# A change to a kernel

A Trainium2 kernel in raw Bass. Each change is traced through the code before it is run; then its result is given, and at the end why.

## The inputs

From the reference program:

~~~python
D_MODEL = 1024
BATCH = 1
SEQ = 512
DEPTH = 2
DEC_BATCH = 8
DEC_SEQ = 4
PAST_LEN = 2048
PAGE_SIZE = 128
HEAD_DIM = 64
NSA_W = D_MODEL // 2
GM_W = D_MODEL // 4
POOL_W = D_MODEL // 4
MIX_W = NSA_W + GM_W + POOL_W
N_HEADS = NSA_W // HEAD_DIM
N_KV_HEADS = 2
GROUP = N_HEADS // N_KV_HEADS
CMP_STRIDE = 16
CMP_LEN = 2 * CMP_STRIDE
CMP_HID = HEAD_DIM
SLC_BLOCK = 64
SLC_TOPK = 16
WINDOW = 512
WIN_QB = 128
SLC_QC = 32
FORCE_SCORE = 1.0e4
ROPE_THETA = 10000.0
SCALE = HEAD_DIM ** -0.5
GM_HEADS = GM_W // HEAD_DIM
GM_CHUNK = 128
POOL_GROUPS = 4
POOL_GW = POOL_W // POOL_GROUPS
POOL_WINDOWS = (2, 4, 8, 16)
POOL_HIST = max(POOL_WINDOWS) - 1
D_FF = 256 * ((8 * D_MODEL // 3 + 255) // 256)
ALPHA = (2 * DEPTH) ** 0.25
BETA = (8 * DEPTH) ** -0.25
LN_EPS = 1e-5
Q_W = N_HEADS * HEAD_DIM
KV_W = 2 * N_KV_HEADS * HEAD_DIM
GATE_W = 3 * N_HEADS
N_IN = SPLITS[-1] + POOL_W
kernel_name = 'nsa_gmlp_pool_hybrid_step'
~~~

The reference program's inputs, by name, type and shape:

~~~text
x_prompt: float32 [1, 512, 1024]
x_sample: float32 [8, 4, 1024]
cache_kv_cmp: float32 [2, 160, 128, 2, 2, 64]
cache_kv_slc: float32 [2, 160, 128, 2, 2, 64]
state_kv_win: float32 [2, 8, 512, 2, 2, 64]
state_pool: float32 [2, 8, 15, 256]
page_table: int32 [8, 16]
ln_g: float32 [2, 3, 1024]
ln_b: float32 [2, 3, 1024]
ffn_w_in: float32 [2, 2, 1024, 5632]
ffn_w_out: float32 [2, 2, 2816, 1024]
w_in: float32 [2, 1024, 2072]
w_o: float32 [2, 1024, 1024]
cmp_pe: float32 [2, 2, 32, 64]
cmp_w1: float32 [2, 2, 32, 64, 64]
cmp_w2: float32 [2, 2, 64, 64]
gm_ln_g: float32 [2, 256]
gm_ln_b: float32 [2, 256]
gm_ws: float32 [2, 4, 128, 128]
gm_b: float32 [2, 4, 128]
pool_w: float32 [2, 4, 64, 64]
pool_scale: float32 [2, 256]
~~~

## The kernel

This version passes the check below. Parts that the changes do not touch are left out, as marked.

~~~python
import numpy as np
import concourse.bass as bass
from concourse import mybir
from contextlib import ExitStack
F32 = mybir.dt.float32
FR = mybir.dt.float32r
BF16 = mybir.dt.bfloat16
I32 = mybir.dt.int32
ACT = mybir.ActivationFunctionType
ALU = mybir.AluOpType
X = mybir.AxisListType.X
ds = bass.ds
# ... lines 13 to 18 left out
KD, KF = D // P, DFF // P
# ... lines 20 to 49 left out
NWI, NWO, NCR = 50, 22, 18
# ... lines 51 to 69 left out
def at(l, per_layer, n):
    return l * per_layer + n
def step(l, steps, name):
    return at(l, len(steps), steps.index(name) + 1)
def build(nc, x_in, wi, wo, cmp_t, slc_k, slc_v, win_k, win_v, win_rows, hist_rows, table, par, consts, tri,
# ... lines 75 to 77 left out
    sem = lambda n: ctx.enter_context(nc.semaphore(n))
    with ctx:
# ... lines 80 to 85 left out
        R = M[:, 0:N_R]
# ... lines 87 to 139 left out
        slc_p = R[:, 0:2 * NSLC].rearrange("p (a n) -> p a n", a=2)
        cmp_p = Z[:, 0:256].rearrange("p (a n) -> p a n", a=2)
        cmp_pT = Z[0:NC_S, 256:512].rearrange("p (a n) -> p a n", a=2)
        blocks = Z[:, 512:576].rearrange("p (a n) -> p a n", a=2)
        imp, sel, ranks = Z[0:64, 576:608], Z[0:64, 608:640], Z[0:64, 640:670]
        slc_mask = Z[:, 672:736].rearrange("p (a n) -> p a n", a=2)
        o_rows = Z[:, 736:992].rearrange("p (a n) -> p a n", a=2)
        gate24 = Z[:, 992:1040].rearrange("p (a n) -> p a n", a=2)
        gates3 = Z[:, 1040:1046].rearrange("p (a b) -> p a b", a=2)
        neg_max = Z[:, 1046:1052].rearrange("p (b a) -> p b a", b=3)
        row_sum = Z[:, 1052:1058].rearrange("p (b a) -> p b a", b=3)
        row_w = Z[:, 1058:1064].rearrange("p (b a) -> p b a", b=3)
        greater = Z[0:64, 1088:1988].rearrange("p (j i) -> p j i", i=30)
        win_pT = Z[:, 2048:3072].rearrange("p (a c n) -> p a c n", a=2, c=NW)
        new_pT = H[0:NS, 5 * PJW:5 * PJW + 512].rearrange("p (b a n) -> p b a n", b=2, a=2)
        den, nmx = sm[:, 0:64], sm[:, 64:128]
        w8 = sm[:, 128:136]
        s2 = sm[:, 136:144]
        row_max = sm[:, 190:192]
        gst = sm[:, 144:174].rearrange("p (t s) -> p t s", t=5)
        gmv = sm[:, 174:184].rearrange("p (t s) -> p t s", t=5)
        grs = sm[:, 184:189]
        pooled = Z[:, 0:2 * T].rearrange("p (a t) -> p a t", a=2)
        pad = Z[:, 0:P - NS]
        def cst(n, rows=P):
            a, w = CONST[n]
            return C[0:rows, a:a + w]
        def prm(n, rows=P):
            a, w = PAR[n]
            return PR[0:rows, a:a + w]
        ident = cst("ident")
        ones = cst("ones")
        cos = cst("cos").rearrange("p (t d) -> p t d", t=5)
        sin = cst("sin").rearrange("p (t d) -> p t d", t=5)
        lnp = prm("ln").rearrange("p (s a k) -> p s a k", s=3, a=2)
        w1 = WI[:, 0, :, :]
        group_of = WI[:, 1, 0, :].rearrange("p (a n) -> p a n", a=2)
        rows_of_group, rows_of_token = WI[0:64, 1, 1:3, :], WI[0:NS, 1, 3:5, :]
        w2 = prm("w2", HD).rearrange("p (c d) -> p c d", c=2)
        x_loaded, x_late, par_loaded, tab_loaded = sem("x_loaded"), sem("x_late"), sem("par_loaded"), sem("tab_loaded")
        con_loaded = sem("con_loaded")
        wi_full = [sem("wi_full0"), sem("wi_full1")]
        wo_full = [sem("wo_full0"), sem("wo_full1")]
        cr_full = [sem("cr_full0"), sem("cr_full1")]
        cr_late = [sem("cr_late0"), sem("cr_late1")]
        wi_done, wo_done, cr_freed = sem("wi_done"), sem("wo_done"), sem("cr_freed")
        sil_ready, gu_freed = sem("sil_ready"), sem("gu_freed")
        y_ready, y_added, sq_ready = sem("y_ready"), sem("y_added"), sem("sq_ready")
        sums_ready, stats_ready, var_ready, std_ready = (sem("sums_ready"), sem("stats_ready"), sem("var_ready"),
                                                         sem("std_ready"))
        xn_ready, x_ready = sem("xn_ready"), sem("x_ready")
        pj_ready, pj_freed, acts_done = sem("pj_ready"), sem("pj_freed"), sem("acts_done")
        rope_ready, gvar_ready, gstd_ready, gv_ready = (sem("rope_ready"), sem("gvar_ready"), sem("gstd_ready"),
                                                        sem("gv_ready"))
        tr_ready, tr_freed = sem("tr_ready"), sem("tr_freed")
        pe_ready, peb_ready = sem("pe_ready"), sem("peb_ready")
        cm_ready, cm_freed, hp_ready, hid_ready = sem("cm_ready"), sem("cm_freed"), sem("hp_ready"), sem("hid_ready")
        w2_ready, kc_ready = sem("w2_ready"), sem("kc_ready")
        sm_pe, sm_dve, sm_act, sm_toact = sem("sm_pe"), sem("sm_dve"), sem("sm_act"), sem("sm_toact")
        sk_ready, sk_freed = sem("sk_ready"), sem("sk_freed")
        cp_pe, cp_dve = sem("cp_pe"), sem("cp_dve")
        sc_ready, nm_ready, p_ready, pt_ready = sem("sc_ready"), sem("nm_ready"), sem("p_ready"), sem("pt_ready")
        weighted = sem("weighted")
        ptc_ready, pv_done, o_freed = sem("ptc_ready"), sem("pv_done"), sem("o_freed")
        gm_ready, gm_done = sem("gm_ready"), sem("gm_done")
        pd_ready, pd_done, pl_ready, pl_done = sem("pd_ready"), sem("pd_done"), sem("pl_ready"), sem("pl_done")
        ct_ready, ct_done = sem("ct_ready"), sem("ct_done")
        stored, out_stored = sem("stored"), sem("out_stored")
        set_up = sem("set_up")
        wi_rounded, wi_split = sem("wi_rounded"), sem("wi_split")
        wo_rounded, wo_split = sem("wo_rounded"), sem("wo_split")
        wm_rounded, wm_split = sem("wm_rounded"), sem("wm_split")
# ... lines 212 to 217 stand in the diff
            eng.sem_inc(waited, 1)
        block = ctx.enter_context(nc.Block())
        @block.sync
        def _(sp):
            def load_wi(l, s, p):
                sp.wait_ge(wi_done, at(l, NWI, s + 1))
                sp.dma_start(WI[:, p, :, :], wi[ds(l * NWI + s, 1), :, :].rearrange("o p (k n) -> p (o k) n", k=16)
                             ).then_inc(wi_full[p], 16)
            def load_wo(l, s, p):
                sp.wait_ge(wo_done, at(l, NWO, s + 1))
                sp.dma_start(WO[:, p, :], wo[ds(l * NWO + s, 1), :, :].rearrange("o p n -> p (o n)")
                             ).then_inc(wo_full[p], 16)
            def ffn_in(l, bi, first):
                with sp.Fori(first, KF // 2) as i:
                    for p in range(2):
                        load_wi(l, bi + 2 * i + p, p)
            def ffn_out(l, bo):
                with sp.Fori(0, KD // 2) as i:
                    for p in range(2):
                        load_wo(l, bo + 2 * i + p, p)
            def load_pages(l, first, n, src, p, width):
                with sp.Fori(0, n // LOT) as g:
                    pages = nc.values_load_multi_w_load_instructions(
                        pt_sb[0:1, ds(first + LOT * g, LOT)], engines=[mybir.EngineType.SP],
                        min_val=0, max_val=NPHYS - 1)[1]
                    for j, page in enumerate(pages):
                        sp.dma_start(CR[:, p, ds((LOT * g + j) * width, width)],
                                     src[ds(l * NPHYS + page, 1), :, :].rearrange("o p n -> p (o n)")
                                     ).then_inc(cr_full[p], 16)
            def load_half(l, a, h, src):
                with sp.Fori(0, 2) as j:
                    pages = nc.values_load_multi_w_load_instructions(
                        pt_sb[0:1, ds(4 * NPG * a + NPG * j + LOT * h, LOT)], engines=[mybir.EngineType.SP],
                        min_val=0, max_val=NPHYS - 1)[1]
                    for n, page in enumerate(pages):
                        sp.dma_start(CR[:, h, ds((LOT * j + n) * P, P)],
                                     src[ds(l * NPHYS + page, 1), :, :].rearrange("o p n -> p (o n)")
                                     ).then_inc(cr_full[h], 16)
            sp.dma_start(x[:, :, 0:TH], x_in[:, :, 0:TH]).then_inc(x_loaded, 16)
            load_wi(0, 0, 0)
            sp.dma_start(x[:, :, TH:T], x_in[:, :, TH:T]).then_inc(x_late, 16)
            load_wi(0, 1, 1)
            sp.dma_start(pt_sb[:, :], table).then_inc(tab_loaded, 16)
            sp.dma_start(C[:, :], consts).then_inc(con_loaded, 16)
            sp.dma_start(TRI[:, :, :], tri).then_inc(con_loaded, 16)
            sp.wait_ge(tab_loaded, 16)
            own(sp)
            with sp.Fori(0, DEPTH) as l:
                ffn_in(l, 0, 1)
                load_wi(l, KF, 0)
                sp.wait_ge(wi_done, at(l, NWI, KF + 2))
                sp.dma_start(WI[:, 1, 0:5, :], wi[ds(l * NWI + KF + 1, 1), :, 0:640].rearrange("o p (k n) -> p (o k) n", k=5)
                             ).then_inc(wi_full[1], 16)
                sp.wait_ge(wi_done, at(l, NWI, KF + 2))
                own(sp)
                with sp.Fori(0, B // 2) as i:
                    for p in range(2):
                        b = 2 * i + p
                        load_wo(l, b, p)
                        sp.wait_ge(cr_freed, at(l, NCR, b + 1))
                        own(sp)
                        load_pages(l, b * NPG, NPG, cmp_t, p, 256)
                with sp.Fori(0, NCH // 2) as i:
                    for p in range(2):
                        load_wo(l, KD + 2 * i + p, p)
                sp.wait_ge(wo_done, at(l, NWO, KD + NCH + 2))
                own(sp)
                def load_groups(first, src):
                    with sp.Fori(0, 2) as a:
                        for h in range(2):
                            sp.wait_ge(cr_freed, at(l, NCR, first + 1 + 2 * a + h))
                            own(sp)
# ... lines 290 to 301 left out
                for p in range(2):
                    load_wi(l, NWI + p, p)
# ... lines 304 to 308 left out
            sp.wait_ge(wi_full[1], 16 * at(DEPTH, NWI // 2, 1))
        @block.gpsimd
        def _(pool):
# ... lines 312 to 314 left out
            pool.drain()
            nc.gpsimd.tensor_tensor(xs_flat[:, 2 * KD * T:2 * KD * T + P - NS], pad, pad, ALU.subtract)
            pool.drain().then_inc(set_up, 1)
# ... lines 318 to 333 left out
            pool.wait_ge(tab_loaded, 16)
            own(pool)
            with pool.Fori(0, DEPTH) as l:
                pool.wait_ge(x_ready, at(l, NX, 1))
                own(pool)
                pool.dma_start(PR[:, :], par[ds(l, 1), :, :].rearrange("o p n -> p (o n)")).then_inc(par_loaded, 16)
                with pool.Fori(0, NCH // 2 - 1) as i:
                    for p in range(2):
                        low_wo(at(l, NCH + KD, p + 3) + 2 * i, p)
                pool.wait_ge(pj_freed, at(l, 30, 30 + 5))
                own(pool)
                pool.wait_ge(wo_done, at(l, NWO, KD + NCH + 2))
                own(pool)
                lw = lambda t, n: t[ds(l, 1)].rearrange(n)
                pool.dma_start(lw(o_pool_p, "o s n -> (o s) n"), pj[P - 15:P, NT - 1, C_P:C_P + 256]).then_inc(stored, 16)
                load_groups(l, B, slc_k, 0)
                ops = lw(o_pool_s, "o b s n -> (o b) s n")
                pool.dma_start(ops[:, 0:11, :], lw(hist_rows, "o b s n -> (o b) s n")[:, 4:15, :]).then_inc(stored, 16)
                pool.dma_start(lw(o_pool_s, "o b s n -> (o b) s n")[:, 11:15, :],
                               pj[0:NS, NT, C_P:C_P + 256]).then_inc(stored, 16)
                ows = lw(o_win_s, "o b s n -> (o b) s n")
                pool.dma_start(ows[:, 0:508, :], lw(win_rows, "o b s n -> (o b) s n")[:, 4:512, :]).then_inc(stored, 16)
                pool.wait_ge(rope_ready, at(l, 5, 5))
                own(pool)
                for i, (op, os) in enumerate(((o_cmp_p, o_cmp_s), (o_slc_p, o_slc_s), (o_win_p, None))):
                    c0 = C_KV + 256 * i
                    pool.dma_start(op[ds(l, 1)].rearrange("o (t p) n -> p (o t) n", p=P),
                                   pj[:, 0:NT, c0:c0 + 256]).then_inc(stored, 16)
                    if os is not None:
                        pool.dma_start(lw(os, "o s n -> (o s) n"), pj[0:NS, NT, c0:c0 + 256]).then_inc(stored, 16)
                    else:
                        pool.dma_start(ows[:, 508:512, :], pj[0:NS, NT, c0:c0 + 256]).then_inc(stored, 16)
                pool.wait_ge(gv_ready, at(l, 1, 1))
                own(pool)
                pool.dma_start(lw(o_gv, "o s n -> (o s) n"), pj[0:NS, NT, C_V:C_V + 256]).then_inc(stored, 16)
                load_groups(l, B, slc_k, 1)
                for a in range(2):
                    load_groups(l, B + 6, slc_v, a)
                for n in range(4):
                    pool.wait_ge(wm_rounded, at(l, 4, n + 1))
                    nc.gpsimd.tensor_tensor(wi_lo[:, n % 2, :, :], WI[:, n % 2, :, :],
                                            wm_hi[:, n % 2, :, :].bitcast(F32), ALU.subtract).then_inc(wm_split, 1)
                with pool.Fori(0, KD // 2) as i:
                    for p in range(2):
                        low_wo(at(l, NCH + KD, NCH + p + 1) + 2 * i, p)
            pool.wait_ge(stored, 16 * 11 * DEPTH)
        @block.tensor
        def _(pe):
            def mm(out, lhsT, rhs, start, stop):
                return nc.tensor.matmul(out, lhsT, rhs, start=start, stop=stop, skip_group_check=True)
            def three(out, ws, xk, first, last):
                for n, (i, j) in enumerate(((0, 0), (0, 1), (1, 0))):
                    r = mm(out, ws[i], xk[j], first and n == 0, last and n == 2)
                return r
            def half(l, p, a, ws, x_at=None, between=None):
                for k in range(KD):
                    if x_at is not None:
                        pe.wait_ge(x_split, at(l, NX, x_at + KD * a + k + 1))
                    for side in range(2):
                        last = three(PS[:, 4 * p + 2 * side + a, 0:TH], [w[:, 8 * side + k, :] for w in ws],
                                     [xs[:, part, k, a * TH:(a + 1) * TH] for part in range(2)],
                                     k == 0, k == KD - 1)
                    if between and k == 1:
                        between()
                return last
            w_first = [wi_first, wi_lo[:, 0, :, :]]
            def first_half(l, f, x_at, between=None):
                pe.wait_ge(first_split, at(l, 2, f + 1))
                pe.wait_ge(gu_freed, at(l, 44, 22 * f + 1))
                own(pe)
                half(l, 0, 0, w_first, x_at, between)
            def ffn_in(l, f, x_at):
                def item(n, p):
# ... lines 407 to 427 stand in the diff
            def ffn_out_3(l, bo):
                y0 = Y_AT[2]
                def products(p, k, a):
                    n = (k >= KH[0]) + (k >= KH[1])
                    hi = h_hi[n][:, k - (0, KH[0], KH[1])[n], :]
                    return three(PS[:, 2 * p + a, 0:TH],
                                 [w[:, k * P:(k + 1) * P] for w in (wo_hi[p], wo_lo[:, p, :])],
                                 [hi[:, a * TH:(a + 1) * TH], h_lo[:, k, a * TH:(a + 1) * TH]],
                                 k == 0, k == KF - 1)
                def begin(i, p):
                    pe.wait_ge(wo_split, at(l, NCH + KD - 2, NCH - 2 + p + 1) + 2 * i)
                    pe.wait_ge(y_added, at(l, NY, y0 + p + 1) + 2 * i)
                    own(pe)
                def item(i, p, first=False):
                    begin(i, p)
                    for k in range(KF):
                        if first and k % 2 == 0:
                            pe.wait_ge(h_split, at(l, KF // 2, k // 2 + 1))
                        for a in range(2):
                            last = products(p, k, a)
                    last.then_inc(wo_done, 1)
                def last_pair():
                    for a in range(2):
                        for p in range(2):
                            if a == 0:
                                begin(KD // 2 - 1, p)
                            for k in range(KF):
                                last = products(p, k, a)
                                if (a, p, k) == (1, 0, 4):
                                    ln_stats(l, 2, 0)
                            last.then_inc(half_ready, 1)
                    pe.drain().then_inc(wo_done, 2)
                item(0, 0, True)
                item(0, 1)
                with pe.Fori(1, KD // 2 - 1) as i:
                    for p in range(2):
                        item(i, p)
                last_pair()
            def ffn_out(l, f, bo, beside):
                y0 = Y_AT[0]
                pe.wait_ge(gu_freed, at(l, 44, 22 * (f + 1) + 2))
                own(pe)
                def product(p, k, a):
                    return mm(PS[:, 2 * p + a, 0:TH], WO[:, p, k * P:(k + 1) * P],
                              h[:, k, a * TH:(a + 1) * TH], k == 0, k == KF - 1)
                def begin(i, p):
                    pe.wait_ge(wo_full[p], 16 * (at(l, NWO // 2, bo // 2 + 1) + i))
                    pe.wait_ge(y_added, at(l, NY, y0 + p + 1) + 2 * i)
                    own(pe)
                def item(i, p, first=False):
                    begin(i, p)
                    if not first:
                        beside(i, p, 0)
                    for k in range(KF):
                        for a in range(2):
                            last = product(p, k, a)
                    last.then_inc(wo_done, 1)
                    if first:
                        beside(i, p, 0)
                    beside(i, p, 1)
                def last_item(i, p):
                    begin(i, p)
                    beside(i, p, 0)
                    for a in range(2):
                        for k in range(KF):
                            last = product(p, k, a)
                            if (a, k) == (1, 2):
                                ln_stats(l, 0, 0)
                        last.then_inc(half_ready, 1)
                        if a == 0:
                            beside(i, p, 1)
                    pe.drain().then_inc(wo_done, 1)
                item(0, 0, True)
# ... lines 501 to 510 left out
            def project(l):
# ... lines 512 to 516 left out
                def chunk(i, p, first=False):
# ... lines 518 to 526 left out
                    pe.drain().then_inc(wo_done, 1)
# ... lines 528 to 539 left out
                pe.drain().then_inc(wo_done, 1)
# ... lines 541 to 594 left out
            def compress_pe(l):
                pe.wait_ge(wi_full[0], 16 * at(l, NWI // 2, KF // 2 + 1))
# ... lines 597 to 606 left out
            def compress_beside(l):
                def beside(i, p, after):
# ... lines 609 to 617 left out
                    if not after:
                        pe.drain().then_inc(cr_freed, 1)
# ... lines 620 to 639 left out
            def cmp_outputs(l):
                pe.wait_ge(sm_dve, step(l, DVE_STEPS, "cmp_columns"))
                pe.wait_ge(wi_full[1], 16 * at(l, NWI // 2, KF // 2 + 1))
# ... lines 643 to 663 left out
            def win_scores(l):
# ... lines 665 to 676 left out
                pe.drain().then_inc(cr_freed, 1)
# ... lines 678 to 687 left out
            def win_values(l):
# ... lines 689 to 700 left out
                pe.drain().then_inc(cr_freed, 1)
            def slc_scores(l, n):
# ... lines 703 to 715 left out
                pe.drain().then_inc(cr_freed, 1)
# ... lines 717 to 731 left out
            def slc_values(l, n):
# ... lines 733 to 746 left out
                pe.drain().then_inc(cr_freed, 1)
# ... lines 748 to 753 left out
            def give_back(l):
                pe.wait_ge(sm_dve, step(l, DVE_STEPS, "outputs_taken"))
                pe.wait_ge(o_freed, at(l, 16, 16))
                pe.drain().then_inc(wi_done, 2)
# ... lines 758 to 876 left out
            def mixer_out(l):
# ... lines 878 to 883 left out
                for n in range(KD // 2 - 1):
                    pe.wait_ge(wm_split, at(l, 4, n + 1))
                    for q in range(2):
                        begin(n, q)
                        for k in range(KD):
                            if n == 0 and q == 0:
                                pe.wait_ge(cat_split, at(l, KD, k + 1))
                            for a in range(2):
                                last = products(n, q, k, a)
                        last.then_inc(y_ready, 1)
                    pe.drain().then_inc(wi_done, 1)
                n = KD // 2 - 1
                pe.wait_ge(wm_split, at(l, 4, n + 1))
                for a in range(2):
                    for q in range(2):
                        if a == 0:
                            begin(n, q)
                        for k in range(KD):
                            last = products(n, q, k, a)
                            if (a, q, k) == (1, 0, 3):
                                ln_stats(l, 1, 0)
                        last.then_inc(half_ready, 1)
                pe.drain().then_inc(wi_done, 1)
            pe.sem_inc(wi_done, 2)
            pe.sem_inc(w2_ready, 2)
            pe.sem_inc(wo_done, 2)
            pe.sem_inc(cr_freed, 2)
            first_half(0, 0, 0)
            with pe.Fori(0, DEPTH) as l:
                ffn_in(l, 0, 0)
                pe.wait_ge(con_loaded, 32)
                pe.wait_ge(set_up, 1)
                own(pe)
                compress_pe(l)
                ffn_out(l, 0, 0, compress_beside(l))
                project(l)
                rows_to_cols(l)
                compress_prompt(l)
                prompt_compressed(l)
                pieces = {
                    AT["keys_1"]: lambda: slc_scores(l, 1), AT["cmp_scores"]: lambda: cmp_scores(l),
                    AT["keys_2"]: lambda: slc_scores(l, 2), AT["cmp_turn"]: lambda: cmp_turn(l),
                    AT["cmp_outputs"]: lambda: cmp_outputs(l), AT["importance"]: lambda: importance(l),
                    AT["keys_3"]: lambda: slc_scores(l, 3), AT["spread_selection"]: lambda: spread_selection(l),
                    AT["win_scores"]: lambda: win_scores(l), AT["win_turn"]: lambda: win_turn(l),
                    AT["win_values"]: lambda: win_values(l),
                    AT["slc_turn_0"]: lambda: slc_turn(l, 0), AT["slc_turn_0"] + 1: lambda: slc_turn(l, 1),
                    AT["slc_turn_0"] + 2: lambda: slc_turn(l, 2), AT["slc_turn_0"] + 3: lambda: slc_turn(l, 3),
                    AT["slc_turn_0"] + 4: lambda: new_turn(l),
                    AT["slc_values_0"]: lambda: slc_values(l, 0), AT["slc_values_1"]: lambda: slc_values(l, 1),
                    AT["slc_turn_1"]: lambda: slc_turn(l, 4), AT["slc_turn_1"] + 1: lambda: slc_turn(l, 5),
                    AT["slc_turn_1"] + 2: lambda: slc_turn(l, 6), AT["slc_turn_1"] + 3: lambda: slc_turn(l, 7),
                    AT["slc_values_2"]: lambda: slc_values(l, 2), AT["slc_values_3"]: lambda: slc_values(l, 3),
                    AT["turn_outputs"]: lambda: turn_outputs(l)}
                prompt_attention(l, pieces)
                give_back(l)
                gating(l)
                pooling(l)
                turn_rows(l)
                mixer_out(l)
                first_half(l, 1, 4 * KD, lambda: ln_stats(l, 1, 1))
                ffn_in(l, 1, 4 * KD)
                ffn_out_3(l, KD + NCH)
                first_half(l, 2, 6 * KD, lambda: ln_stats(l, 2, 1))
        @block.scalar
        def _(act):
            def af(out, in_, func, **kw):
                return nc.scalar.activation(out, in_, func, **kw)
            def round_wi(l, bi, p, i):
                act.wait_ge(wi_full[p], 16 * (at(l, NWI // 2, bi // 2 + 1) + i))
                af(wi_hi[:, p, :, :], WI[:, p, :, :], ACT.Copy).then_inc(wi_rounded, 1)
            def round_wo(l, bo, p, i):
                act.wait_ge(wo_full[p], 16 * (at(l, NWO // 2, bo // 2 + 1) + i))
                af(wo_hi[p][:, :], WO[:, p, :], ACT.Copy).then_inc(wo_rounded, 1)
            def round_first(l, bi):
                act.wait_ge(wi_full[0], 16 * at(l, NWI // 2, bi // 2 + 1))
# ... lines 960 to 966 stand in the diff
                    for p in range(2):
                        silu(i, p)
                        round_wi(l, bi, p, i + 1)
                silu(KF // 2 - 1, 0)
# ... lines 971 to 976 stand in the diff
                    af(h_hi[0][:, ds(2 * i, 2), :], h[:, ds(2 * i, 2), :], ACT.Copy).then_inc(h_rounded, 1)
                round_wo(l, KD + NCH, 1, 0)
                for j in range(2):
                    k = KH[0] + 2 * j
                    act.wait_ge(gu_freed, at(l, 44, KF + k + 2 + 2))
                    af(h_hi[1][:, 2 * j:2 * j + 2, :], h[:, k:k + 2, :], ACT.Copy).then_inc(h_rounded, 1)
                act.wait_ge(gu_freed, at(l, 44, 2 * KF + 2))
                af(h_hi[2][:, :, :], h[:, KH[1]:KF, :], ACT.Copy).then_inc(h_rounded, 1)
            def round_wm(l, n):
                act.wait_ge(wi_full[n % 2], 16 * at(l, NWI // 2, (KF + 2) // 2 + 1 + n // 2))
                af(wm_hi[:, n % 2, :, :], WI[:, n % 2, :, :], ACT.Copy).then_inc(wm_rounded, 1)
            def mixer_out(l):
                for k in range(KD):
                    act.wait_ge(ct_done, at(l, 3, min(max(k - 2, 1), 3)))
                    af(xs[:, 0, k, :], cat[:, k, :], ACT.Copy).then_inc(cat_rounded, 1)
                round_wm(l, 1)
                for k in range(KD - 2):
                    act.wait_ge(y_added, at(l, NY, Y_AT[1] + k + 3))
                    af(sq, x[:, k, :], ACT.Square).then_inc(sq_ready, 1)
                    if k in (1, 3):
                        round_wm(l, k // 2 + 2)
            def square_half(l, s, n, k, a):
                act.wait_ge(y_added, at(l, NY, Y_AT[s] + n + 3))
                af(sq[:, a * TH:(a + 1) * TH], x[:, k, a * TH:(a + 1) * TH], ACT.Square).then_inc(sq_ready, 1)
            def squares_3(l):
                with act.Fori(0, KD // 2 - 1) as i:
                    for p in range(2):
                        act.wait_ge(y_added, at(l, NY, Y_AT[2] + p + 3) + 2 * i)
                        af(sq, x[:, ds(2 * i + p, 1), :].rearrange("p o t -> p (o t)"), ACT.Square).then_inc(sq_ready, 1)
                        round_wo(l, KD + NCH, p, i + 1)
            def squares(l, beside):
                def square(i, p):
                    beside(i, p)
                    act.wait_ge(y_added, at(l, NY, Y_AT[0] + p + 3) + 2 * i)
                    af(sq, x[:, ds(2 * i + p, 1), :].rearrange("p o t -> p (o t)"), ACT.Square).then_inc(sq_ready, 1)
                with act.Fori(0, KD // 2 - 1) as i:
                    for p in range(2):
                        square(i, p)
                square(KD // 2 - 1, 0)
                beside(KD // 2 - 1, 1)
            def deviation(l, s, a):
                act.wait_ge(var_ready, at(l, 6, 2 * s + a + 1))
                r = rs[:, a * TH:(a + 1) * TH]
                af(r, r, ACT.Sqrt, bias=cst("eps")).then_inc(std_ready, 1)
                act.wait_ge(par_loaded, 16 * at(l, 1, 1))
            def rounded(l, s, a, k):
                act.wait_ge(xn_ready, at(l, NX, 2 * KD * s + KD * a + k + 1))
                sl = slice(a * TH, (a + 1) * TH)
                af(xs[:, 0, k, sl], x[:, k, sl], ACT.Identity, bias=lnp[:, s, 1, k:k + 1]).then_inc(hi_ready, 1)
            def shifted(l, s, a, k):
                act.wait_ge(x_split, at(l, NX, 2 * KD * (s + 1) + KD * a + k + 1))
                xk = x[:, k, a * TH:(a + 1) * TH]
                af(xk, xk, ACT.Identity, bias=lnp[:, s, 1, k:k + 1]).then_inc(x_ready, 1)
            def ln(l, s):
                chunks = (KD - 1,) if s == 0 else (KD - 2, KD - 1)
                def squares_of(a, n):
                    square_half(l, s, KD - len(chunks) + a * len(chunks) + n, chunks[n], a)
                if s == 0:
                    round_wo(l, KD, 0, 0)
                for n in range(len(chunks)):
                    squares_of(0, n)
                if s == 1:
                    round_first(l, KF + 6)
                deviation(l, s, 0)
                for k in range(KD):
                    rounded(l, s, 0, k)
                    if k == 1 and s == 2:
                        act.wait_ge(half_ready, at(l, NHF, HF_AT[2] + 3))
                        own(act)
                        round_first(l, NWI)
                    if k in (1, 3) and s == 1:
                        squares_of(1, k // 2)
                    if k == 3 and s == 0 or k == 5 and s == 2:
# ... lines 1050 to 1054 left out
                if s == 2:
                    squares_of(1, 1)
                    round_wi(l, NWI, 1, 0)
# ... lines 1058 to 1068 left out
            def project(l):
# ... lines 1070 to 1081 left out
                act.drain()
# ... lines 1083 to 1092 left out
            def compress_pe(l):
                act.wait_ge(pe_ready, at(l, 1, 1))
                af(peb[:, :], PS[0:HD, 7, 0:2], ACT.Copy)
                act.drain().then_inc(peb_ready, 1)
# ... lines 1097 to 1153 left out
                        act.wait_ge(nm_ready, at(l, 64, u + 1))
                        if u >= 3:
                            act.wait_ge(pt_ready, at(l, 64, u - 2))
                        af(pbuf[:, u % 3, 0:n], PS[:, u % 2, 0:n], ACT.Exp, bias=nmx[:, u:u + 1], scale=SCALE,
                           accum_out=den[:, u:u + 1]).then_inc(p_ready, 1)
                    if u in pieces:
                        pieces[u]()
            def pooling(l):
                for g in range(4):
                    if g == 1:
                        round_wm(l, 0)
                    act.wait_ge(pl_ready, at(l, 4, g + 1))
                    for a in range(2):
                        last = af(cat[g % 2 * HD:g % 2 * HD + HD, 6 + g // 2, a * TH:(a + 1) * TH],
                                  PS[0:HD, (7, 4)[a], 0:TH], ACT.Copy, scale=prm("ps", HD)[:, g:g + 1])
                    last.then_inc(pl_done, 1)
                act.drain()
            act.sem_inc(hid_ready, 1)
            act.sem_inc(x_ready, 1)
            act.sem_inc(sk_freed, 2)
            for a in range(2):
                act.wait_ge((x_loaded, x_late)[a], 16)
                for k in range(KD):
                    sl = slice(a * TH, (a + 1) * TH)
                    af(xs[:, 0, k, sl], x[:, k, sl], ACT.Copy).then_inc(hi_ready, 1)
                if a == 0:
                    round_first(0, 0)
            round_wi(0, 0, 1, 0)
            with act.Fori(0, DEPTH) as l:
                ffn_in(l, 0, 0)
                compress_pe(l)
                squares(l, compress_beside(l))
                ln(l, 0)
                project(l)
                act.wait_ge(gvar_ready, at(l, 1, 1))
                act.wait_ge(con_loaded, 32)
                af(grs, gmv[:, :, 1], ACT.Sqrt, bias=cst("eps")).then_inc(gstd_ready, 1)
                for v in range(2):
                    gelu(at(l, 18, 16), v, NC_P)
                prompt_compressed(l)
                pieces = {
                    AT["keys_1"] + 1: lambda: key_scores(l, 1), AT["cmp_softmax"]: lambda: cmp_exp(l),
                    AT["keys_2"] + 1: lambda: key_scores(l, 2), AT["keys_3"] + 1: lambda: key_scores(l, 3),
                    AT["win_exp"]: lambda: win_exp(l), AT["slc_exp_0"]: lambda: slc_exp(l, 0),
                    AT["slc_exp_1"]: lambda: slc_exp(l, 1), AT["win_columns"] + 2: lambda: win_columns(l),
                    AT["slc_turn_0"] + 1: lambda: slc_columns(l, 0), AT["slc_turn_0"] + 2: lambda: slc_columns(l, 1),
                    AT["slc_turn_0"] + 3: lambda: slc_columns(l, 2), AT["slc_turn_0"] + 4: lambda: slc_columns(l, 3),
                    AT["slc_turn_0"] + 5: lambda: new_columns(l),
                    AT["slc_turn_1"] + 1: lambda: slc_columns(l, 4), AT["slc_turn_1"] + 2: lambda: slc_columns(l, 5),
                    AT["slc_turn_1"] + 3: lambda: slc_columns(l, 6), AT["slc_turn_1"] + 4: lambda: slc_columns(l, 7)}
                prompt_attention(l, pieces)
                pooling(l)
                mixer_out(l)
                ln(l, 1)
                ffn_in(l, 1, KF + 6)
                round_h(l)
                squares_3(l)
                ln(l, 2)
        @block.vector
        def _(dve):
            V = nc.vector
            def settle():
                dve.drain()
            def tt(out, a, b, op):
                return V.tensor_tensor(out, a, b, op)
            def low_first(n):
                dve.wait_ge(wi_rounded, n)
                tt(wi_lo[:, 0, :, :], WI[:, 0, :, :], wi_first[:, :, :].bitcast(F32), ALU.subtract)\
                    .then_inc(first_split, 1)
            def low_wi(l, f, n, p):
                dve.wait_ge(wi_rounded, at(l, 2 * KF, KF * f + 1) + n)
                tt(wi_lo[:, p, :, :], WI[:, p, :, :], wi_hi[:, p, :, :].bitcast(F32), ALU.subtract)\
                    .then_inc(wi_split, 1)
# ... lines 1227 to 1232 stand in the diff
                with dve.Fori(0, KF // 2 - 1) as i:
                    for p in range(2):
                        product(i, p)
                        low_wi(l, f, 2 * i + p + 2, p)
                for p in range(2):
                    product(KF // 2 - 1, p)
            def low_h(l):
                with dve.Fori(0, KH[0] // 2) as i:
                    dve.wait_ge(h_rounded, at(l, KF // 2, 1) + i)
                    tt(h_lo[:, ds(2 * i, 2), :], h[:, ds(2 * i, 2), :], h_hi[0][:, ds(2 * i, 2), :].bitcast(F32),
                       ALU.subtract).then_inc(h_split, 1)
                for n, k in ((1, KH[0]), (1, KH[0] + 2), (2, KH[1])):
                    dve.wait_ge(h_rounded, at(l, KF // 2, k // 2 + 1))
                    o = k - KH[n - 1]
                    tt(h_lo[:, k:k + 2, :], h[:, k:k + 2, :], h_hi[n][:, o:o + 2, :].bitcast(F32), ALU.subtract)\
                        .then_inc(h_split, 1)
            def add_y(l, s, beside=None):
                V.memset(ysum, 0.0)
                V.memset(qsum, 0.0)
                settle()
                dve.wait_ge(x_ready, at(l, NX, 2 * KD * s + 1))
                own(dve)
                def whole(i, p):
                    if beside:
                        beside(i, p, 0)
                    if s == 1:
                        dve.wait_ge(y_ready, at(l, KD - 2, p + 1) + 2 * i)
                    else:
                        dve.wait_ge(wo_done, at(l, NWO, (KD + NCH) * (s // 2) + p + 3) + 2 * i)
                    xk = x[:, ds(2 * i + p, 1), :].rearrange("p o t -> p (o t)")
                    V.scalar_tensor_tensor(xk.rearrange("p (a t) -> p a t", a=2),
                                           xk.rearrange("p (a t) -> p a t", a=2), ALPHA,
                                           PS[:, 2 * p:2 * p + 2, 0:TH], ALU.mult, ALU.add)
                    dve.drain().then_inc(y_added, 1)
                    tt(ysum, ysum, xk, ALU.add)
                    dve.wait_ge(sq_ready, at(l, NY, Y_AT[s] + p + 1) + 2 * i)
                    tt(qsum, qsum, sq, ALU.add)
                    if beside:
                        beside(i, p, 1)
                    settle()
                with dve.Fori(0, KD // 2 - 1) as i:
                    for p in range(2):
                        whole(i, p)
                if s == 0:
                    whole(KD // 2 - 1, 0)
                    beside(KD // 2 - 1, 1, 0)
            def add_half(l, s, a, n, after=None):
                sl = slice(a * TH, (a + 1) * TH)
                chunks = (KD - 1,) if s == 0 else (KD - 2, KD - 1)
                k, m = chunks[n], a * len(chunks) + n
                dve.wait_ge(half_ready, at(l, NHF, HF_AT[s] + m + 1))
                V.scalar_tensor_tensor(x[:, k, sl], x[:, k, sl], ALPHA, PS[:, 2 * (k % 2) + a, 0:TH], ALU.mult, ALU.add)
                dve.drain().then_inc(y_added, 1)
                tt(ysum[:, sl], ysum[:, sl], x[:, k, sl], ALU.add)
                if after:
                    after()
                dve.wait_ge(sq_ready, at(l, NY, Y_AT[s] + KD - len(chunks) + m + 1))
                tt(qsum[:, sl], qsum[:, sl], sq[:, sl], ALU.add)
                if n == len(chunks) - 1:
                    dve.drain().then_inc(sums_ready, 1)
                else:
                    settle()
            def variance(l, s, a):
                sl = slice(a * TH, (a + 1) * TH)
                m, r = mu[:, sl], rs[:, sl]
                dve.wait_ge(stats_ready, at(l, 12, 4 * s + 2 * a + 1))
                V.tensor_scalar(m, PS[:, 4 + a, 0:TH], 1.0 / D, None, ALU.mult)
                settle()
                tt(r, m, m, ALU.mult)
                settle()
                dve.wait_ge(stats_ready, at(l, 12, 4 * s + 2 * a + 2))
                V.scalar_tensor_tensor(r, PS[:, 6 + a, 0:TH], 1.0 / D, r, ALU.mult, ALU.subtract).then_inc(var_ready, 1)
            def normalise(l, s, a, beside):
# ... lines 1306 to 1437 left out
            def hidden_sum(base, v, n, pages):
# ... lines 1439 to 1448 left out
                dve.drain().then_inc(cm_freed, 1)
# ... lines 1450 to 1483 left out
            def add_rows(br):
# ... lines 1485 to 1487 left out
                dve.drain().then_inc(sm_dve, 1)
            def cmp_maxima(l):
# ... lines 1490 to 1492 left out
                dve.drain().then_inc(sm_toact, 1)
# ... lines 1494 to 1502 left out
            def cmp_take(l):
# ... lines 1504 to 1512 left out
                dve.drain().then_inc(sm_dve, 1)
# ... lines 1514 to 1534 left out
            def mask(l):
# ... lines 1536 to 1538 left out
                dve.drain().then_inc(sm_dve, 1)
            def win_rows(l):
# ... lines 1541 to 1547 left out
                dve.drain().then_inc(sm_dve, 1)
                for a in range(2):
                    maxima_of(l, win_p[:, a, :], 1, a)
                dve.drain().then_inc(sm_toact, 1)
# ... lines 1552 to 1556 left out
            def slc_rows(l, a):
# ... lines 1558 to 1563 left out
                dve.drain().then_inc(sm_toact, 1)
# ... lines 1565 to 1569 left out
            def take_outputs(l):
# ... lines 1571 to 1576 left out
                dve.drain().then_inc(sm_dve, 1)
# ... lines 1578 to 1620 left out
            def prompt_attention(l, pieces):
# ... lines 1622 to 1637 left out
                def take(i):
# ... lines 1639 to 1644 left out
                    dve.drain().then_inc(o_freed, 1)
# ... lines 1646 to 1669 left out
            def pooling(l):
                for g in range(4):
# ... lines 1672 to 1677 left out
                    dve.drain().then_inc(pd_done, 1)
            def turn_rows(l):
                dve.drain().then_inc(ct_done, 1)
                for k in range(2):
# ... lines 1682 to 1684 left out
                    dve.drain().then_inc(ct_done, 1)
# ... lines 1686 to 1784 left out
def kernel(**inputs):
# ... lines 1786 to 1793 left out
    wi = np.zeros((L, NWI, P, 16, P), f)
# ... lines 1795 to 1801 left out
    wi = wi.reshape(L * NWI, P, 2048)
# ... lines 1803 to 1864 left out
~~~

## The check

Each version is built for the chip and then run in the instruction-level simulator with its race detector on. The run must end, and the outputs must be finite and agree with the reference within bounds. A version can fail by a data race, a semaphore race, a deadlock, NaN or inf, wrong values, a read of memory that it has not written, or a refusal by the build. The simulator fills memory that was never written with NaN and refuses most reads of bytes that still belong to an earlier tile.

## Change 1, to the kernel above

~~~diff
--- before.py
+++ after.py
@@ -212,6 +212,7 @@
         cat_rounded, cat_split = sem("cat_rounded"), sem("cat_split")
         h_rounded, h_split = sem("h_rounded"), sem("h_split")
         x_split, first_split = sem("x_split"), sem("first_split")
+        gate_done = sem("gate_done")
         half_ready, hi_ready, wo_early = sem("half_ready"), sem("hi_ready"), sem("wo_early")
         waited = sem("waited")
         def own(eng):
@@ -407,21 +408,23 @@
                     pe.wait_ge(wi_split, at(l, 2 * (KF - 1), (KF - 1) * f) + n)
                     pe.wait_ge(gu_freed, at(l, 44, 22 * f + 1) + n)
                     own(pe)
-                    for k in range(KD):
-                        for side in range(2):
+                    for side in range(2):
+                        for k in range(KD):
                             for a in range(2):
                                 last = three(PS[:, 4 * p + 2 * side + a, 0:TH],
                                              [w[:, p, 8 * side + k, :] for w in (wi_hi, wi_lo)],
                                              [xs[:, part, k, a * TH:(a + 1) * TH] for part in range(2)],
                                              k == 0, k == KD - 1)
-                    last.then_inc(wi_done, 1)
+                        last.then_inc((gate_done, wi_done)[side], 1)
                 w1 = [w[:, 1, :, :] for w in (wi_hi, wi_lo)]
                 pe.wait_ge(wi_split, at(l, 2 * (KF - 1), (KF - 1) * f + 1))
                 pe.wait_ge(gu_freed, at(l, 44, 22 * f + 2))
                 own(pe)
                 half(l, 1, 0, w1)
                 half(l, 0, 1, w_first, x_at).then_inc(wi_done, 1)
+                pe.drain().then_inc(gate_done, 1)
                 half(l, 1, 1, w1).then_inc(wi_done, 1)
+                pe.drain().then_inc(gate_done, 1)
                 with pe.Fori(0, (KF - 2) // 4) as i:
                     for q in range(4):
                         item(4 * i + q + 2, q % 2)
@@ -960,7 +963,7 @@
                 af(wi_first[:, :, :], WI[:, 0, :, :], ACT.Copy).then_inc(wi_rounded, 1)
             def ffn_in(l, f, bi):
                 def silu(i, p):
-                    act.wait_ge(wi_done, at(l, NWI, (KF + 6) * f + p + 3) + 2 * i)
+                    act.wait_ge(gate_done, at(l, 2 * KF, KF * f + p + 1) + 2 * i)
                     act.wait_ge(gu_freed, at(l, 44, 22 * f + p + 1) + 2 * i)
                     af(sil[:, p, :, :], PS[:, 4 * p:4 * p + 2, 0:TH], ACT.Silu).then_inc(sil_ready, 1)
                 with act.Fori(0, KF // 2 - 1) as i:
@@ -971,6 +974,8 @@
                 if f == 1:
                     round_wo(l, KD + NCH, 0, 0)
                 silu(KF // 2 - 1, 1)
+                act.wait_ge(wi_done, at(l, NWI, (KF + 6) * f + KF + 2))
+                own(act)
             def round_h(l):
                 with act.Fori(0, KH[0] // 2) as i:
                     act.wait_ge(gu_freed, at(l, 44, KF + 2 + 2) + 2 * i)
@@ -1227,6 +1232,8 @@
             def ffn_in(l, f):
                 def product(i, p):
                     dve.wait_ge(sil_ready, at(l, 44, 22 * f + p + 1) + 2 * i)
+                    dve.wait_ge(wi_done, at(l, NWI, (KF + 6) * f + p + 3) + 2 * i)
+                    own(dve)
                     V.scalar_tensor_tensor(h[:, ds(2 * i + p, 1), :].rearrange("p o (a t) -> p (o a) t", a=2),
                                            sil[:, p, :, :], 0.5, PS[:, 4 * p + 2:4 * p + 4, 0:TH],
                                            ALU.mult, ALU.mult).then_inc(gu_freed, 1)
~~~

### Trace

1. The diff, hunk by hunk.
 - Hunk 1 adds one semaphore, `gate_done`.
 - Hunk 2, PE `item`: the loop nest goes from k/side/a to side/k/a. The last matmul of side 0 raises `gate_done`, that of side 1 raises `wi_done`. Banks are `4 * p + 2 * side + a`. After each of the two prologue items a `pe.drain()` raises `gate_done`.
 - Hunk 3, ACT `silu`: the wait on `wi_done` becomes a wait on `gate_done`.
 - Hunk 4, ACT: after the last silu, a wait on `wi_done` plus `own(act)`.
 - Hunk 5, DVE `product`: a wait on `wi_done` plus `own(dve)`.

2. Constants. D_FF = 256 * ((2730 + 255) // 256) = 2816, so KF = 22, and KD = 8. NWI = 50 = 22 + 6 + 22. The 6 in between come from `give_back` (2) and `mixer_out` (3 + 1).

3. Does `gate_done` count right? Per `ffn_in` the prologue gives 2 and the Fori gives (22 - 2) // 4 = 5 trips of 4, so 20. That is 22 per call and 44 per layer. The silu wait is 44l + 22f + p + 1 + 2i.
 - l=0, f=0, item 0: 1.
 - Item 10 (i=5, p=0): 11.
 - Item 21 (i=10, p=1): 22.
 - f=1, item 0: 23.
 - l=1, item 0: 45.
 Each is the count after that very item's gate half, with no initial credit given or needed. Every increment comes from PE in program order, by matmul completion or by drain, so no foreign increment can satisfy a wait early.

4. Does `wi_done` still count right? PE starts it at 2. Items still raise it once each, so after item n of half f it is 50l + 28f + n + 3. The DVE wait `(KF + 6) * f + p + 3` plus 2i equals that: item 0 is 3, item 21 of f=1 is 52. The final ACT wait is 28f + 24, which is 2 + 22 for f=0: exactly item 21. The numbers agree.

5. Does the reordered accumulation break a group? Each bank holds one group: start at k == 0 in the first product, stop at k == 7 in the third. For p=0 side 0 alternates banks 0 and 1, then side 1 alternates banks 2 and 3. No two groups share a bank, so one `first_mm` cannot clear another group's bits.

6. PSUM collision: Silu reads `PS[:, 4 * p:4 * p + 2, 0:TH]`, banks 0-1 or 4-5, while PE writes 2-3 or 6-7 of the same item. The Trainium skill's PSUM page has a collision only within one bank and quadrant, so these are disjoint. The increment sits on the matmul with a=1, k=7. The TensorE page states that matmuls complete in program order, so bank a=0 is finished as well.

7. Who reuses the banks? Item n waits `gu_freed` at 22f + 1 + n. With the initial 2 that `round_h`'s `KF + 2 + 2` implies, that is product n-2 done. Product n-2 waited `sil_ready` of n-2, so silu n-2 has finished reading banks 4p and 4p+1, and product itself read 4p+2 and 4p+3. For item 12 this is product 10, count 13. Closed.

8. The prologue: item 0 gets a=0 from `first_half`, then a=1 from `half(l, 0, 1, ...)`, then the drain. Item 1 gets both halves before its drain. Silu 0 and 1 therefore see complete gate banks.

9. Product n reads the up banks. Formerly sil_ready carried `wi_done` through ACT; now silu can finish while up is still running. The new DVE wait on `wi_done` stands directly before the read. It also covers `low_wi`, which rewrites `wi_lo[:, p]` after product n: item n has finished reading it.

10. What else did ACT's old wait protect? After `silu(i, p)` comes `round_wi(l, bi, p, i + 1)`, writing `wi_hi[:, p]`, which item n's up half may still be reading. Is it unordered? It waits `wi_full[p]` for item n+2. The load of s = n+2 on SP waits `wi_done` at 50l + n + 3 (shifted by 28 for f=1), which is item n whole. For n=2: load 4 waits 5, and item 2 brings it to 5. The write is thus held behind the up matmuls. Closed by `load_wi`, in every trip.

11. After silu of item 20 with f=1, `round_wo(l, KD + NCH, 0, 0)` writes `wo_hi[0]`. It waits only `wo_full[0]`, and its load depends on `wo_done`, so item 20's up half may be in flight. Does `wo_hi[0]` share bytes with `wi_hi[:, 0]`? The allocation is left out. In `ln(l, 2)`, `round_first` waits `half_ready` at HF_AT[2] + 3, both halves of the p=0 item, which suggests `wi_first` shares space with `wo_hi[0]`; `wi_first` was last read in item 0. If `wo_hi[0]` (2816 columns) ran on past `wi_first` (2048) into `wi_hi[:, 0]`, it would cover 768 columns there. Side 0 occupies columns 0-1023, already read when `gate_done` rises. Only another overlay would collide; the printed lines show none.

12. `round_wo(l, KD + NCH, 1, 0)` and the `h_hi` writes in `round_h` come after the new ACT wait for item 21, so they keep their former order. For f=0 the same wait covers what follows.

13. Deadlock: DVE product n waits PE item n. PE item n waits product n-2 and the split made after it. ACT silu n waits gate n and product n-2. The final ACT wait needs item 21, whose inputs come from earlier ACT and DVE work. No cycle. One more semaphore leaves the printed list below the 256 on the core, of which some are reserved.

14. Forecast: counts, banks and cross-engine order all close. The riskiest access is `round_wi` over `wi_hi[:, p]` beside the up half, closed by `sp.wait_ge(wi_done, at(l, NWI, s + 1))`. What stays open is the unseen overlay of `wo_hi[0]`, which would be a data race. A pass is the likelier result.

Verdict before the run: it passes the check (chance of passing: 71 in 100).

### Result

The version passed the check. It also gave the right result on a Trainium2 chip.

## Why change 1 passed

A near version failed with a data race:

~~~text
RaceCondition: Single-core race (core 0)
WRITE(h_hi0_52) without proper synchronization with prior op READ(xs_60) which is PE instruction #6698, but this WRITE is only synchronized with PE instructions through #6695.
Prior Instruction I-8312 :  PE Matmult out=[dt.float32@PS_set+3072:[[4096, 128], [1, 272]]] in=[dt.float32r@xs_60_set:[[8800, 128], [1, 272]], dt.float32r@wi_lo_56_set+3072:[[4096, 128], [1, 128]]] start_tensor_calc=False stop_tensor_calc=False tile_size=(128, 128) tile_position=(0, 0) 
[cut]
~~~

From that version to this one:

~~~diff
--- before.py
+++ after.py
@@ -975,4 +975,6 @@
                     round_wo(l, KD + NCH, 0, 0)
                 silu(KF // 2 - 1, 1)
+                act.wait_ge(wi_done, at(l, NWI, (KF + 6) * f + KF + 2))
+                own(act)
             def round_h(l):
                 with act.Fori(0, KH[0] // 2) as i:
~~~

The weakest place is the storage shared by `h_hi[0]` and `xs`. `round_h` begins writing `h_hi[0]` once `gu_freed` reaches `at(l, 44, KF + 2 + 2)`, which is 26 in layer 0. With the initial 2 and the 22 products of f=0, that covers only products 0 and 1 of f=1, so it says nothing about item 21.

In the old kernel `silu(KF // 2 - 1, 1)` waited for `wi_done` of item 21, so every read of `xs` was over. Now it waits for `gate_done`, raised after side 0, while side 1 still reads `xs`. The added `act.wait_ge(wi_done, at(l, NWI, (KF + 6) * f + KF + 2))` restores that order: for f=1 the value is 52 in layer 0, the count after item 21.

The near version lacked the wait and `own(act)`. Its message names the pair: a write of `h_hi0_52` against PE #6698 reading `xs_60`, with the write ordered only through #6695. The read's output at element 3072 is bank 6, and `wi_lo` at 3072 is p=1, row 8: the third product of side 1, k=0, a=0. #6695 is then likely side 0's last matmul, three earlier. The deciding rule, that an increment covers only PE work up to its own matmul, comes from the code and the message.

The trace in hindsight. The forecast was right. Step 12 decided it: `round_h` follows the new wait for item 21, and step 4 counted that wait correctly. Step 12 did not say that `h_hi[0]` shares bytes with `xs`, and step 14 named `round_wi` as the riskiest access, though the near run failed in `round_h`. Step 11 rested on a guess about the left-out overlay of `wo_hi[0]`; the passing run shows no race there in the simulator, and the chip gave the right result. Step 7's initial 2 of `gu_freed` is inferred, and the wait `at(l, 44, 22 * (f + 1) + 2)` in `ffn_out` agrees with it.

To carry over. When a semaphore is raised earlier by splitting an item into halves, list every later write on the waiting engine that relied on the whole item, including writes into buffers overlaid on the matmul operands. Check the last trip, where no further load wait stands between.
